# A change to a kernel

A Trainium2 kernel in raw Bass. Each change is traced through the code before it is run; then its result is given, and at the end why.

## The inputs

From the reference program:

~~~python
D_MODEL = 1024
BATCH = 1
SEQ = 256
DEPTH = 2
GRID_W = 64
Q_BLOCK = 128
EPS = 1e-6
MIN_FORGET = 1e-20
A_HEADS = 6
A_KV_HEADS = 2
A_GROUP = A_HEADS // A_KV_HEADS
A_HEAD_DIM = 64
A_AXIS_DIM = A_HEAD_DIM // 2
ROPE_THETA = 10000.0
A_WIDTH = A_HEADS * A_HEAD_DIM
A_KV_WIDTH = A_KV_HEADS * A_HEAD_DIM
B_HEADS = 4
B_HEAD_DIM = 48
B_V_DIM = 2 * B_HEAD_DIM
B_QK_WIDTH = B_HEADS * 2 * B_HEAD_DIM
B_WIDTH = B_HEADS * B_V_DIM
C_HEADS = 4
C_KEY_DIM = 64
C_VAL_DIM = 64
C_KEY_WIDTH = C_HEADS * C_KEY_DIM
C_VAL_WIDTH = C_HEADS * C_VAL_DIM
C_CHUNK = 16
D_MIX = A_WIDTH + B_WIDTH + C_VAL_WIDTH
IN_SPLITS = (A_WIDTH, A_KV_WIDTH, A_KV_WIDTH,
             B_QK_WIDTH, B_QK_WIDTH, B_WIDTH,
             C_KEY_WIDTH, C_KEY_WIDTH, C_KEY_WIDTH, C_VAL_WIDTH, C_VAL_WIDTH)
IN_COLS = A_WIDTH + 2 * A_KV_WIDTH + 2 * B_QK_WIDTH + B_WIDTH + 3 * C_KEY_WIDTH + 2 * C_VAL_WIDTH
D_FF = 2816
CONV_W = 3
HEAD_DIM = 64
D_MIX_2 = D_MODEL
D_FF_2 = 2752
NEG_INF = -1e30
def setup_inputs(seed=0):
    out = dict(first_inputs(seed))
    for name, value in second_inputs(seed + 1).items():
        if name != "x":
            out[name + "_2"] = value
    return out
def setup_inputs(seed=0):
    import zlib
    import numpy as np
    out = dict(_drawn_inputs(seed))
    spreads = {}
    factors = {'a_q_norm': 8.0,
     'a_k_norm': 8.0,
     'b_q_norm': 4.32,
     'b_k_norm': 4.499,
     'b_sub_norm': 4.035,
     'c_lb_logits': 3.246,
     'c_out_norm': 6.294,
     'conv_b': 3.641,
     'ev_conv_b_2': 4.69,
     'ev_ln_g_2': 3.803,
     'ev_ln_b_2': 22.419,
     'ev_q_norm_g_2': 8.0,
     'ev_k_norm_g_2': 8.0,
     'ev_sinks_2': 200.0,
     'od_q_norm_g_2': 8.0,
     'od_k_norm_g_2': 8.0,
     'od_pool_scale_2': 9.214}
    for name, (base, spread) in spreads.items():
        noise = np.random.default_rng([zlib.crc32(name.encode()), seed]).standard_normal(out[name].shape)
        drawn = base * np.exp(spread * noise) if base else spread * noise
        out[name] = __import__('jax').numpy.asarray(drawn.astype(out[name].dtype))
    for name, factor in factors.items():
        out[name] = (out[name] * factor).astype(out[name].dtype)
    return out
~~~

## The kernel

This version passes the check below. Parts that the changes do not touch are left out, as marked.

~~~python
import math
import numpy as np
P = 128
D = 1024
SEQ = 256
DC = D // P
FC = 22
KD = FC // 2
RING = 4
EPS = 1e-6
LOWEST = -3.0e38
PHASES = [("mix1", 0), ("ffn1", 0), ("mix1", 1), ("ffn1", 1), ("ffn2", 0), ("even", 0),
# ... lines 13 to 19 left out
PRM = {}
# ... lines 21 to 29 left out
ROW_LAM, ROW_SUB, ROW_CON, ROW_SINK, NROW = 0, 384, 384 + 768, 384 + 768 + 512, 384 + 768 + 512 + 8
# ... lines 31 to 35 left out
def shape_constants():
# ... lines 37 to 43 left out
    row, col = t // 64, t % 64
    half = 16
    inv = (np.float32(10000.0) ** (-np.arange(0, 32, 2, dtype=np.float32) / np.float32(32))).astype(np.float32)
    axis = (p % 64) // 32
# ... lines 48 to 67 left out
    def __init__(self, rows, d, bias, v, vw, chunk, base, cnt=None, sink=None, h=0):
        self.rows, self.d, self.bias, self.v, self.vw = rows, d, bias, v, vw
        self.chunk, self.base, self.cnt, self.sink, self.h = chunk, base, cnt, sink, h
def build_program(nc, xin, wa, wb, prm_d, row_d, const_d, bias_d, mask_d, pw_d, out):
# ... lines 72 to 75 left out
    ACT, ALU, AX = mybir.ActivationFunctionType, mybir.AluOpType, mybir.AxisListType
# ... lines 77 to 89 left out
    with ctx:
        def sb(name, shape, dt=f32, c=ctx):
            return c.enter_context(nc.sbuf_tensor(name, shape, dt))
        def sem(name):
            return ctx.enter_context(nc.semaphore(name))
# ... lines 95 to 101 left out
        mh, ml = mx[:, 0, :], mx[:, 1, :]
        prm = sb("prm", [P, NPRM])
        row = sb("row", [P, NROW])
# ... lines 105 to 114 left out
        eps = sb("eps", [P, 1])
        par = sb("par", [P, 32])
        small = sb("small", [P, 96])
# ... lines 118 to 122 left out
        tv = sb("tv", [P, 2, 1024])
# ... lines 124 to 132 left out
        gb = [ctx.enter_context(nc.psum_tensor(f"gb{n}", [P, 512], f32)) for n in range(4)]
        mb = [ctx.enter_context(nc.psum_tensor(f"mb{n}", [P, 512], f32)) for n in range(4)]
# ... lines 135 to 138 left out
        tmo = y[:, 7 * SEQ:12 * SEQ].rearrange("p (a b) -> p a b", a=2)
        tms = y[:, 0:5 * SEQ].rearrange("p (a b) -> p a b", a=2)
# ... lines 141 to 149 left out
        def mc(buf, c, n=1):
            return buf[:, c * SEQ:(c + n) * SEQ]
# ... lines 152 to 155 left out
        def view(ap, dims):
            return AP(ap.tensor, ap.offset, [list(ap.ap[0])] + dims)
# ... lines 158 to 180 left out
        OWN = {"mix1": ("rotated roped attn_copied mix_psum mix_sbuf gate_sigs gates_ready k_packed level_scores diag_copied level_copied totals q_up k_up stats "
                        "stats_log stats_rsd c_copied").split(),
               "even": "sigmoids diagonals operands taps_multiplied convolved ln_operand ln_sum ln_log ln_rsd ln_out ln_sig".split(), "odd": ["mix_psum", "pooled"]}
        M = {n: {w: sem(f"{k}{l}_{w}") for w in NAMES + OWN[k]}
             for n, (k, l) in enumerate(PHASES) if k in IN_UNITS}
        def norm_gain(n):
            kind, l = PHASES[n]
            return {"mix1": ("n1", 8 * l), "ffn1": ("nf", 8 * l), "even": ("n2", 8), "odd": ("n2", 32),
                    "ffn2": ("n2", 8 * (0, 2, 3, 5)[l % 4])}[kind]
        def qk_groups(kind, l):
            if kind == "mix1":
                return ([(0, [("aq", l), ("aq", l)], 64), (2, [("aq", l), ("ak", l)], 64)] +
                        [(M1_B + 2 * h, [("bq", l), ("bk", l)], 48) for h in range(4)])
            if kind == "even":
                return [(9, [("ek", 0), ("eq", 0)], 64), (11, [("eq", 0), ("eq", 0)], 64), (13, [("eq", 0)], 64)]
            return [(4 + 2 * c, [("oq", 0), ("ok", 0)], 64) for c in range(4)]
        V_GROUPS = {"mix1": [(M1_AV, 1, 0), (M1_CG, 2, 768), (M1_CV, 2, 512), (M1_BV, 2, 128), (M1_BV + 2, 1, 384)],
                    "even": [(8, 1, 0)], "odd": [(0, 2, 0), (2, 2, 256)]}
        def heads(kind):
            if kind == "mix1":
                return ([Head([(M1_AQ + h % 3, M1_AK, 64 * (h // 3))], 64, None, 64 * (h // 3), 64, h % 3, 64 * (h // 3))
                         for h in A_ORDER] +
                        [Head([(M1_B + 2 * h, M1_B + 2 * h + 1, 0), (M1_B + 2 * h, M1_B + 2 * h + 1, 64)], 48,
                              -(2.0 ** (-2.0 * (h + 1))) * 48 ** 0.5, 128 + 96 * h, 96, None, 0, h=h) for h in range(4)])
            if kind == "even":
                return [Head([(10 + c, 9, 64 * g)], 64, 1.0, 64 * g, 64, 4 + c, 64 * g, sink=c + 4 * g)
# ... lines 207 to 213 stand in the diff
        NL = len(LEVELS)
        W = {"mix1": [(1, "sqr", 0), (2, "sum", 0), (2, "norm", 0), (3, "sqr", 1), (4, "sum", 1), (4, "norm", 1),
                      (5, "rotate", 0), (5, "rope", 0), (6, "turn", 0), (7, "rotate", 1), (7, "rope", 1),
                      (9, "attn", 0), (10, "attn", 1), (11, "attn", 2), (12, "attn", 3), (13, "attn", 4), (13, "gates", 0),
                      (14, "attn", 5), (16, "level", 0), (17, "turn", 1), (17, "level", 1), (18, "turn", 2),
                      (18, "level", 2), (19, "level", 3), (19, "turn", 3), (20, "level", 4), (20, "turn", 4), (20, "sqr", 2),
# ... lines 220 to 228 stand in the diff
                      (7, "conv", 9), (8, "taps", 3), (8, "conv", 10), (8, "diag", 4), (9, "turn", 0), (9, "convolved", 0),
                      (9, "conv", 11), (9, "diag", 5), (10, "diag", 6), (11, "sqr", 0), (11, "diag", 7), (12, "sum", 0),
                      (12, "norm", 0), (12, "sqr", 1), (12, "taps", 4), (13, "attn", 0), (13, "sum", 1), (13, "norm", 1),
                      (13, "sqr", 2), (13, "taps", 5), (14, "attn", 1), (14, "sum", 2), (14, "norm", 2), (14, "attn", 2),
                      (14, "taps", 6), (14, "attn", 3), (14, "taps", 7), (14, "attn", 4), (14, "convolved", 1),
                      (14, "attn", 5), (14, "ln", 0), (14, "ln", 1), (14, "attn", 6), (14, "ln", 2), (14, "attn", 7),
                      (14, "attn", 8), (14, "kout", 0), (14, "ln", 3), (14, "attn", 9), (14, "ln", 4),
                      (14, "kout", 1), (14, "attn", 10), (14, "ln", 5), (14, "ksplit", 0), (14, "attn", 11), (14, "ksplit", 1)],
             "odd": [(2, "turn", 0), (4, "turn", 1), (5, "sqr", 0), (6, "sum", 0), (6, "norm", 0), (7, "sqr", 1), (8, "sum", 1),
                     (8, "norm", 1), (8, "attn", 0), (9, "sqr", 2), (9, "attn", 1), (10, "sum", 2), (10, "norm", 2),
                     (10, "attn", 2), (11, "sqr", 3), (11, "attn", 3), (12, "sum", 3), (12, "norm", 3), (12, "attn", 4),
# ... lines 240 to 252 stand in the diff
                if (w, k) == (what, t):
                    return n
                n += outputs(kind, w, k)
        BIASED = {k: [hd.bias is not None for hd in heads(k) for _ in hd.rows] for k in W}
        MISC = mb[2]
        def sums_of(o):
            return gb[o % 4][:, o // 4 * SEQ:(o // 4 + 1) * SEQ]
        INIT_STEP = 8
        def bank_of(kind, u):
            if kind == "even":
                return u % 3
            return u % 4 if kind != "mix1" or u < 13 else u % 2
        def taps_of(part):
            return range(8 * part, min(31, 8 * part + 8))
# ... lines 267 to 272 left out
        def group_of(kind, l, c):
            return max(g for g, (c0, _, _) in enumerate(qk_groups(kind, l)) if c0 <= c)
# ... lines 275 to 281 left out
        def _(sp):
            sp.dma_start(raw[:, 0, 0:DC * P], wa[0, :, :]).then_inc(s_raw[0], 16)
# ... lines 284 to 286 left out
            for i in range(1, RING):
                sp.dma_start(raw[:, i, 0:DC * P], wa[i, :, :]).then_inc(s_raw[i], 16)
                if i == 1:
                    sp.dma_start(con[:, :], const_d).then_inc(s_one, 16)
            sp.dma_start(row[:, :], AP(row_d.tensor, 0, [[0, P], [1, NROW]])).then_inc(s_con, 16)
# ... lines 292 to 328 left out
        def _(pool):
            steps = [0]
            def link(ins):
                steps[0] += 1
                ins.then_inc(s_pch, 1)
                pool.wait_ge(s_pch, steps[0])
            nc.gpsimd.memset(gs[:, :, :], 0.0).then_inc(s_eps, 1)
            nc.gpsimd.memset(eps[:, :], EPS).then_inc(s_eps, 1)
            def norm(n):
                for c in range(DC):
# ... lines 339 to 342 left out
                    else:
                        link(nc.gpsimd.tensor_tensor(sq[:, 0:SEQ], xc, xc, ALU.mult))
                        ins = nc.gpsimd.tensor_tensor(acc[:, :], acc[:, :], sq[:, 0:SEQ], ALU.add)
# ... lines 346 to 356 left out
            def key_level(m, b):
# ... lines 358 to 366 left out
                for hp in range(2):
                    kv = view(kk[:, hp, 0, 0:1], [[2 * w, nblk // 2], [SEQ + w, 2], [1, w]])
                    tot = view(src[:, 3 * hp + 1, 1:2], [[2, nblk // 2], [step - 1, 2], [0, w]])
                    ins = nc.gpsimd.tensor_tensor(kv, kv, tot, ALU.mult)
# ... lines 371 to 379 left out
            def pool_chunk(m, c, n):
# ... lines 381 to 389 left out
                p, sums = atf[:, c * SEQ:(c + 1) * SEQ], bufs[(c + 1) % 2]
# ... lines 391 to 393 left out
                nc.gpsimd.tensor_tensor(p, p, yc(12 + c), ALU.subtract).then_inc(m["pooled"], 1)
            for n, (kind, l) in enumerate(PHASES):
# ... lines 396 to 405 left out
                else:
                    F, G = F0[n], G0[n]
                    pool.wait_ge(s_rs, n + 1)
                    with pool.Fori(0, FC // 2) as it:
                        for j in range(2):
# ... lines 411 to 415 left out
                            part = ds(it * (2 * SEQ) + j * SEQ, SEQ)
                            pool.wait_ge(s_guh, it * 2 + (F + j + 1))
                            nc.gpsimd.tensor_tensor(gul[:, part], gu[:, j, :], guh[:, part].bitcast(f32),
                                                    ALU.subtract).then_inc(s_gul, 1)
        @block.scalar
        def _(act):
            def split(i, slot, nt, loaded):
# ... lines 423 to 425 left out
                nc.scalar.activation(wh[:, slot, 0:nt * P], raw[:, slot, 0:nt * P], ACT.Copy).then_inc(s_hi, 1)
# ... lines 427 to 429 left out
            def gain_hi(n, c):
                if n < NPH:
# ... lines 432 to 435 left out
                    if isinstance(c, int):
                        part, at0 = slice(c * SEQ, (c + 1) * SEQ), slice(g + c, g + c + 1)
                    else:
                        part, at0 = ds(c * SEQ, SEQ), ds(c + g, 1)
                    nc.scalar.activation(hh[:, part], x[:, part], ACT.Copy, scale=prm[:, at0]).then_inc(s_hh, 1)
            def roots():
                nc.scalar.preload_act_table_set("natural_log_exp_and_others")
            def norm(n):
                roots()
                act.wait_ge(s_ss, n + 1)
                nc.scalar.activation(rstd[:, :], MISC[:, 0:SEQ], ACT.Ln, bias=eps[:, 0:1], scale=1.0 / D).then_inc(s_lg, 1)
                act.wait_ge(s_lg, n + 1)
                nc.scalar.activation(rstd[:, :], rstd[:, :], ACT.Exp, scale=-0.5).then_inc(s_rs, 1)
# ... lines 449 to 481 left out
            def attention(m, kind, hs, t):
                if 3 <= t < len(hs) + 3:
# ... lines 484 to 487 left out
                    nc.scalar.activation(ptb[:, j % 2, :], mb[2][:, :], ACT.Copy).then_inc(m["probsT"], 1)
                if t < len(hs):
                    softmax_exp(m, hs, t)
                if 4 <= t < len(hs) + 4:
                    j = t - 4
                    h = hs[j]
                    if h.chunk is None:
                        act.wait_ge(m["attn_out"], j + 1)
                        nc.scalar.activation(tmo[:, :, 96 * h.h:96 * (h.h + 1)], pair(mb[3][:, :])[:, :, 0:96],
                                             ACT.Copy).then_inc(m["attn_copied"], 1)
                    elif j % 2 == 1:
                        act.wait_ge(m["attn_out"], j + 1)
                        half = (j // 2) % 2
                        nc.scalar.activation(mc(mh, h.chunk), mb[3][:, half * SEQ:(half + 1) * SEQ],
                                             ACT.Copy).then_inc(m["mix_hi"], 1)
            def do(what, g, m, n, kind, l):
                if what == "sum":
# ... lines 505 to 507 left out
                    nc.scalar.activation(sq[:, 0:w], MISC[:, 0:w], ACT.Ln, bias=eps[:, 0:1], scale=1.0 / d).then_inc(m["qk_log"], 1)
                    act.wait_ge(m["qk_log"], g + 1)
                    nc.scalar.activation(sq[:, 0:w], sq[:, 0:w], ACT.Exp, scale=-0.5).then_inc(m["qk_rsd"], 1)
                elif what == "turn":
                    _, w, at0 = V_GROUPS[kind][g]
                    act.wait_ge(m["v_transposed"], g + 1)
                    nc.scalar.activation(tv[:, :, at0:at0 + w * P], pair(MISC[:, :])[:, :, 0:w * P], ACT.Copy).then_inc(m["v_tokens"], 1)
                elif what == "attn":
# ... lines 516 to 520 left out
                elif what == "level":
                    if g == 0:
                        pack_keys(m, 1)
                        act.wait_ge(m["level_scores"], 1)
                        for b in range(2):
                            nc.scalar.activation(square_blocks(b), level_bank(gb[2 + b]), ACT.Copy).then_inc(m["diag_copied"], 1)
                    elif g < NL:
                        pack_keys(m, g + 1)
                    elif g == NL + 1:
                        act.wait_ge(m["level_scores"], NL + 2)
                        for b in range(2):
                            nc.scalar.activation(cross_blocks(b), level_bank(gb[2 + b]), ACT.Copy).then_inc(m["diag_copied"], 1)
# ... lines 533 to 546 stand in the diff
                    if g == 3:
                        roots()
                elif what == "diag":
                    if g >= 4:
                        act.wait_ge(m["taps_multiplied"], g - 3)
                    for k in taps_of(g % 4):
                        last = nc.scalar.activation(dg[:, k, :], ident, ACT.Copy, scale=col("ecw", 31 * (2 * (g // 4) + 1) + k))
                    last.then_inc(m["diagonals"], 1)
                elif what == "convolved":
                    c = 2 * g + 1
                    act.wait_ge(m["taps_multiplied"], 4 * g + 4)
                    nc.scalar.activation(yc(2 * c), gb[3][:, 0:SEQ], ACT.Identity, bias=col("ecb", c)).then_inc(m["convolved"], 1)
                elif what == "ln" and g == 2:
                    act.wait_ge(m["ln_sum"], 2)
                    nc.scalar.activation(rstd[:, :], MISC[:, 0:SEQ], ACT.Ln, bias=eps[:, 0:1], scale=1.0 / 512).then_inc(m["ln_log"], 1)
                    act.wait_ge(m["ln_log"], 1)
                    nc.scalar.activation(rstd[:, :], rstd[:, :], ACT.Exp, scale=-0.5).then_inc(m["ln_rsd"], 1)
                elif what == "ln" and g == 4:
                    for c in range(4):
                        act.wait_ge(m["ln_out"], c + 1)
                        nc.scalar.activation(yc(2 * c + 1), yc(2 * c), ACT.Silu, bias=col("lnb", c)).then_inc(m["ln_sig"], 1)
                    for c in range(4):
                        act.wait_ge(m["ln_sig"], c + 1)
                        nc.scalar.activation(mc(mh, c), yc(2 * c + 1), ACT.Copy).then_inc(m["mix_hi"], 1)
                elif what == "ksplit":
                    split_next(U0[n] + IN_UNITS[kind] + g + RING)
                elif what == "pool":
                    act.wait_ge(m["mix_psum"], g + 1)
                    nc.scalar.activation(mc(mh, 4 + g), MISC[:, 0:SEQ], ACT.Copy, scale=col("ps", g)).then_inc(m["mix_hi"], 1)
            def mixer(n, kind, l):
                m, nin = M[n], IN_UNITS[kind]
                for u in range(nin + 1):
                    if u < nin:
                        split_next(U0[n] + u + RING)
                    if n == 0 and u == INIT_STEP:
                        act.wait_ge(s_ini, 1)
                        nc.scalar.activation(par[:, 8:16], par[:, 0:8], ACT.Exp).then_inc(s_inie, 1)
# ... lines 584 to 591 left out
            def feed_forward(n, kind, l):
                F, C, U, conv = F0[n], G0[n], U0[n], kind == "ffn1"
                def up(it, j, last, both=False):
# ... lines 595 to 603 left out
                    if both:
                        act.wait_ge(s_pe, i + 1)
                        nc.scalar.activation(low[0:HALF, j, 0, :], gb[2 * j][0:HALF, SEQ:2 * SEQ], ACT.Copy).then_inc(s_gl, 1)
                        nc.scalar.activation(low[HALF:P, j, 1, :], gb[2 * j][HALF:P, SEQ:2 * SEQ], ACT.Copy).then_inc(s_vl, 1)
# ... lines 608 to 611 left out
                        nc.scalar.activation(guh[:, ds(it * (2 * SEQ) + j * SEQ, SEQ)], gu[:, j, :], ACT.Copy).then_inc(s_guh, 1)
                        return
                    if not conv:
                        act.wait_ge(s_pe, i + 1)
                        nc.scalar.activation(low[:, j, 0, :], gb[2 * j][:, SEQ:2 * SEQ], ACT.Copy).then_inc(s_gl, 1)
# ... lines 617 to 619 left out
                    if conv:
                        nc.scalar.activation(tap[:, j, :], gate, ACT.Identity,
                                             bias=prm[:, ds(it * 2 + (PRM["cb"] + l * FC + j), 1)],
                                             scale=prm[:, ds(it * 2 + (PRM["cw"] + (3 * l + 1) * FC + j), 1)]).then_inc(s_tap, 1)
# ... lines 624 to 630 left out
                    nc.scalar.activation(low[:, j, 1, :], gb[2 * j + 1][:, SEQ:2 * SEQ], ACT.Copy).then_inc(s_vl, 1)
                    ahead(1)
                    act.wait_ge(s_gu, p + 1)
                    nc.scalar.activation(guh[:, ds(it * (2 * SEQ) + j * SEQ, SEQ)], gu[:, j, :], ACT.Copy).then_inc(s_guh, 1)
# ... lines 635 to 669 left out
            for c in range(DC):
                nc.scalar.activation(mc(atf, c), mc(x, c), ACT.Square).then_inc(s_sqx, 1)
# ... lines 672 to 680 left out
        def _(dve):
            steps = [0]
            def link(ins):
                steps[0] += 1
                ins.then_inc(s_dch, 1)
                dve.wait_ge(s_dch, steps[0])
# ... lines 687 to 690 left out
            def split(i, slot, nt):
                dve.wait_ge(s_hi, i + 1)
                nc.vector.tensor_tensor(wl[:, slot, 0:nt * P], raw[:, slot, 0:nt * P], wh[:, slot, 0:nt * P].bitcast(f32),
                                        ALU.subtract).then_inc(s_lo, 1)
# ... lines 695 to 697 left out
            def gain_lo(n, c):
                if n < NPH:
# ... lines 700 to 702 left out
                    if isinstance(c, int):
                        part, at0 = slice(c * SEQ, (c + 1) * SEQ), slice(g + c, g + c + 1)
                    else:
                        part, at0 = ds(c * SEQ, SEQ), ds(c + g, 1)
                    nc.vector.scalar_tensor_tensor(out=hl[:, part], in0=x[:, part], scalar=prm[:, at0],
                                                   in1=hh[:, part].bitcast(f32), op0=ALU.mult, op1=ALU.subtract).then_inc(s_hl, 1)
            def start_values():
# ... lines 710 to 720 left out
                nc.vector.reduce_sum(par[:, 4:8], prod, axis=AX.X).then_inc(s_ini, 1)
# ... lines 722 to 741 left out
            def head_norm(m, g, kind, l):
                c, gains, _ = qk_groups(kind, l)[g]
                dve.wait_ge(m["qk_rsd"], g + 1)
                for k, (name, at0) in enumerate(gains):
                    gain = col(name, at0) if name != "bq" else bqs[:, 4 * l + (c - M1_B) // 2:4 * l + (c - M1_B) // 2 + 1]
                    ins = nc.vector.scalar_tensor_tensor(out=yc(c + k), in0=yc(c + k), scalar=gain,
# ... lines 748 to 797 left out
            def layer_norm(m, g):
# ... lines 799 to 811 left out
                elif g == 5:
                    done = before("even", "ln", 4)
                    for c in range(4):
                        dve.wait_ge(m["mix_hi"], done + c + 1)
                        nc.vector.tensor_tensor(mc(ml, c), yc(2 * c + 1), mc(mh, c).bitcast(f32), ALU.subtract).then_inc(m["mix_lo"], 1)
            def row_max(m, hs, t):
                h = hs[t]
                for k in range(len(h.rows)):
# ... lines 820 to 822 left out
                    s, scale = mb[r % 2][:, :], h.d ** -0.5
# ... lines 824 to 834 left out
                    if h.sink is not None:
                        link(nc.vector.tensor_scalar(small[:, 16 + o:18 + o], small[:, 16 + o:18 + o], scale,
                                                     row[:, ROW_SINK + h.sink:ROW_SINK + h.sink + 1], ALU.mult, ALU.max))
                        scale = 1.0
                    nc.vector.tensor_scalar(small[:, o:o + 2], small[:, 16 + o:18 + o], -scale, None, ALU.mult).then_inc(m["maxima"], 1)
            def normalise(m, hs, t, l):
# ... lines 841 to 843 left out
                sums = small[:, 8 + o:8 + o + 2 * nr]
# ... lines 845 to 869 left out
            def level(m, v):
# ... lines 871 to 875 left out
                for k in range(2):
                    nc.vector.copy_predicated(square_blocks(k), view(msk[:, b, 0:1], [[0, 2], [0, 2], [1, P]]),
                                              level_bank(gb[2 + k])).then_inc(m["level_copied"], 1)
                if b >= 1:
                    dve.wait_ge(m["totals"], b)
                for hp in range(2):
                    qv = view(qq[:, hp, 0, 0:1], [[2 * w, nblk // 2], [SEQ + w, 2], [1, w]])
                    tot = view(src[:, 3 * hp, 1:2], [[2, nblk // 2], [src.shape[-1] - 1, 2], [0, w]])
                    ins = nc.vector.tensor_tensor(qv, qv, tot, ALU.mult)
                ins.then_inc(m["q_up"], 1)
            def attention(m, kind, hs, t, l):
                if t < len(hs):
                    row_max(m, hs, t)
                if 1 <= t <= len(hs):
                    normalise(m, hs, t - 1, l)
                if outputs(kind, "attn", t):
                    j = (t - 4) // 2
                    c = hs[t - 4].chunk
# ... lines 894 to 930 stand in the diff
                elif what == "rope":
                    rope(m, g)
                elif what == "gates":
                    gates(m, l)
                elif what == "conv":
                    convolve(m, g // 4, g % 4)
                elif what == "operand":
                    operand_of(m, g)
                elif what == "attn":
# ... lines 940 to 947 stand in the diff
                    split_next(U0[n] + IN_UNITS[kind] + g + RING)
                elif what == "pool":
                    dve.wait_ge(m["mix_hi"], before(kind, "pool", g) + 1)
                    nc.vector.scalar_tensor_tensor(out=mc(ml, 4 + g), in0=MISC[:, 0:SEQ], scalar=col("ps", g),
                                                   in1=mc(mh, 4 + g).bitcast(f32), op0=ALU.mult, op1=ALU.subtract).then_inc(m["mix_lo"], 1)
            def mixer(n, kind, l):
                m, nin = M[n], IN_UNITS[kind]
                dve.wait_ge(s_tab, T0[n])
                for u in range(nin + 1):
                    if u < nin:
                        dve.wait_ge(s_pe, U0[n] + u + 1)
                        nc.vector.tensor_tensor(yc(u), gb[bank_of(kind, u)][:, 0:SEQ], rstd[:, :], ALU.mult).then_inc(s_y, 1)
# ... lines 960 to 964 left out
                for r in range(placed(kind, "ksplit"), LATE):
# ... lines 966 to 978 left out
            def feed_forward(n, kind, l):
                F, C, U, conv = F0[n], G0[n], U0[n], kind == "ffn1"
                def up(it, j, last, both=False):
# ... lines 982 to 989 left out
                    if both:
                        gate, t = gs[0:HALF, j, 1:SEQ + 1], tap[0:HALF, j, :]
                        dve.wait_ge(s_gl, it * 2 + (B0[n] + j + 1))
                        nc.vector.tensor_tensor(gate, gb[2 * j][0:HALF, 0:SEQ], low[0:HALF, j, 0, :], ALU.add).then_inc(s_gadd, 1)
# ... lines 994 to 1005 left out
                    if not conv:
                        dve.wait_ge(s_gl, it * 2 + (B0[n] + j + 1))
                        nc.vector.tensor_tensor(gate, gb[2 * j][:, 0:SEQ], low[:, j, 0, :], ALU.add).then_inc(s_gadd, 1)
# ... lines 1009 to 1011 left out
                    else:
                        dve.wait_ge(s_pe, i + 1)
                        nc.vector.tensor_tensor(gate, gb[2 * j][:, 0:SEQ], rstd[:, :], ALU.mult).then_inc(s_gs, 1)
# ... lines 1015 to 1079 left out
        def _(pe):
# ... lines 1081 to 1131 left out
            def level(m, v, n):
# ... lines 1133 to 1145 left out
                for i in range(2):
                    for h in range(4):
                        hp, b0 = h // 2, 64 * (h % 2)
                        part = slice(b0, b0 + 64)
# ... lines 1150 to 1164 left out
            def scores(m, kind, l, hs, t):
# ... lines 1166 to 1169 left out
                for k, (qc, kc_, b0) in enumerate(hs[t].rows):
                    r = row0(hs, t) + k
                    part = slice(b0, b0 + hs[t].d)
# ... lines 1173 to 1188 left out
            def attend(m, kind, hs, t):
                h = hs[t]
                groups = V_GROUPS[kind]
                pe.wait_ge(m["v_tokens"], 1 if kind == "mix1" and h.chunk is not None else len(groups))
                pe.wait_ge(m["probsT"], t + 1)
                pt = ptb[:, t % 2, :]
                if h.chunk is None:
                    if h.h == 0:
                        pe.wait_ge(m["mix_lo"], 3)
                    else:
                        pe.wait_ge(m["attn_copied"], h.h)
# ... lines 1200 to 1203 left out
                else:
                    j = t // 2
                    if j >= 1 and t % 2 == 0:
                        pe.wait_ge(m["mix_lo"], before(kind, "attn", 2 * j + 3) + 1)
# ... lines 1208 to 1211 left out
            def do(what, g, m, n, kind, l):
# ... lines 1213 to 1221 left out
                elif what == "turn":
# ... lines 1223 to 1227 left out
                    for cc in range(w):
                        for tile in range(2):
                            last = nc.tensor.transpose(MISC[:, tile * SEQ + cc * P:tile * SEQ + (cc + 1) * P],
                                                       y[:, (c + cc) * SEQ + tile * P:(c + cc) * SEQ + (tile + 1) * P], ident)
                    last.then_inc(m["v_transposed"], 1)
                elif what == "attn":
# ... lines 1234 to 1242 left out
                elif what == "cout":
# ... lines 1244 to 1246 left out
                    for tile in range(2):
                        for h in range(4):
                            for s in range(2):
                                last = nc.tensor.matmul(gb[2][:, tile * SEQ + 64 * h:tile * SEQ + 64 * (h + 1)],
                                                        at[:, s, h, tile * P:(tile + 1) * P], tv[:, s, 512 + 64 * h:512 + 64 * (h + 1)],
# ... lines 1252 to 1264 stand in the diff
                    c = g // 4
                    pe.wait_ge(m["operands"], c + 1)
                    pe.wait_ge(m["diagonals"], g + 1)
                    if g == 4:
                        pe.wait_ge(m["convolved"], 1)
                    for k in taps_of(g % 4):
                        last = nc.tensor.matmul(gb[3][:, 0:SEQ], dg[:, k, :], operand[c][:, k:k + SEQ], start=k == 0, stop=k == 30)
# ... lines 1272 to 1285 left out
                elif what == "kout":
                    out_rows(m, n, kind, g)
                elif what == "pool":
                    pe.wait_ge(m["pooled"], g + 1)
                    take_misc(m["mix_lo"], before(kind, "pool", g) + 1)
                    nc.tensor.matmul(MISC[:, 0:SEQ], poolw[:, g, :], atf[:, g * SEQ:(g + 1) * SEQ], start=True,
# ... lines 1292 to 1298 stand in the diff
                bank = sums_of(o)
                nc.tensor.matmul(bank, a, mc(mh, c), start=r == 0 and o < 4, stop=False, skip_group_check=True)
                nc.tensor.matmul(bank, a, mc(ml, c), start=False, stop=False, skip_group_check=True)
                return nc.tensor.matmul(bank, b, mc(mh, c), start=False, stop=r == DC - 1, skip_group_check=True)
            def out_rows(m, n, kind, r):
                operands_of(m, n, kind, r)
                if r == 0:
                    pe.wait_ge(s_y, Y0[n] + IN_UNITS[kind])
                    if kind == "mix1":
                        pe.wait_ge(m["c_copied"], 1)
# ... lines 1309 to 1337 left out
            def feed_forward(n, kind, l):
                F, U = F0[n], U0[n]
                def up(it, j, first, units=2):
                    for k in range(units):
# ... lines 1342 to 1347 left out
                        slot, bank = (U + 2 * j + k) % RING, gb[2 * j + k]
# ... lines 1349 to 1379 left out
def units_of(w):
    k, n = w.shape
    return w.reshape(k // P, P, n // P, P).transpose(2, 1, 0, 3).reshape(n // P, P, k)
# ... lines 1383 to 1392 left out
def row_units(w, order):
    return w.reshape(DC, P, D)[order]
# ... lines 1395 to 1400 left out
def kernel(**inputs):
# ... lines 1402 to 1406 left out
    def m1_columns(w):
        c = np.split(w, np.cumsum([384, 128, 128, 384, 384, 384, 256, 256, 256, 256]), axis=1)
        aq, ak, av, bq, bk, bv, cq, cf, cb, cv, cg = c
        aq = aq.reshape(D, 2, 3, 64).transpose(0, 2, 1, 3).reshape(D, 384)
        bq, bk = (pad_to(t.reshape(D, 8, 48), 64, 2).reshape(D, 512) for t in (bq, bk))
        bqk = np.stack([bq.reshape(D, 4, P), bk.reshape(D, 4, P)], 2).reshape(D, 1024)
        return np.concatenate([aq, ak, av, cq, cf, cb, cg, cv, bv, bqk], 1)
    def m1_rows(w):
        return np.concatenate([w[:384].reshape(2, 3, 64, D).transpose(1, 0, 2, 3).reshape(384, D), w[384:]], 0)
    def ev_columns(w):
        val, gate, q, k, v = np.split(w, np.cumsum([512, 512, 512, 128]), axis=1)
# ... lines 1418 to 1420 left out
    def od_columns(w):
        q, k, v, u = np.split(w, 4, axis=1)
        qk = np.stack([q.reshape(D, 4, P), k.reshape(D, 4, P)], 2).reshape(D, 1024)
        return np.concatenate([v, qk, u], 1)
    def ev_rows(w):
        return np.concatenate([w[:512], w[512:].reshape(2, 4, 64, D).transpose(1, 0, 2, 3).reshape(512, D)], 0)
# ... lines 1427 to 1433 stand in the diff
            wa += [units_of(od_columns(a["od_w_in_2"][0])), row_units(a["od_w_out_2"][0], [0, 4, 1, 5, 6, 2, 7, 3])]
        elif kind == "ffn1":
            wa.append(up_units(a["w_up"][l][:, :ff], a["w_up"][l][:, ff:]))
            wb.append(down_units(a["w_down"][l]))
        else:
            i, j = l // 2, l % 2
            wa.append(up_units(a["ffn_w_gate_2"][i, j], a["ffn_w_up_2"][i, j]))
# ... lines 1441 to 1454 left out
    row = np.concatenate([a["b_lambda"].ravel(), a["b_sub_norm"].ravel(), a["c_out_norm"].ravel(), a["ev_sinks_2"].ravel()])
    const, bias, mask = shape_constants()
# ... lines 1457 to 1469 left out
~~~

## The check

Each version is built for the chip and then run in the instruction-level simulator with its race detector on. The run must end, and the outputs must be finite and agree with the reference within bounds. A version can fail by a data race, a semaphore race, a deadlock, NaN or inf, wrong values, a read of memory that it has not written, or a refusal by the build. The simulator fills memory that was never written with NaN and refuses most reads of bytes that still belong to an earlier tile.

## Change 1, to the kernel above

~~~diff
--- before.py
+++ after.py
@@ -207,7 +207,7 @@
                         for c in range(4) for g in range(2)]
             return [Head([(4 + 2 * (h // 2), 5 + 2 * (h // 2), 64 * (h % 2))], 64, 1.0, 64 * h, 64, h // 2, 64 * (h % 2), cnt=True)
                     for h in range(8)]
-        OUT_CHUNKS = {"mix1": [0, 1, 2, 3, 4, 5, 6, 7], "even": [4, 5, 6, 0, 1, 2, 3, 7], "odd": [0, 4, 1, 5, 6, 2, 7, 3]}
+        OUT_CHUNKS = {"mix1": [0, 1, 2, 6, 7, 3, 4, 5], "even": [4, 5, 6, 0, 1, 2, 3, 7], "odd": [0, 4, 1, 5, 6, 2, 7, 3]}
         LATE = DC - 3
         def row0(hs, t):
             return sum(len(h.rows) for h in hs[:t])
@@ -220,9 +220,9 @@
                       (21, "level", 5), (21, "sum", 2), (21, "norm", 2), (22, "level", 6), (22, "sqr", 3), (23, "level", 7),
                       (23, "sum", 3), (23, "attn", 6), (23, "norm", 3), (24, "level", 8), (24, "sqr", 4), (25, "sum", 4),
                       (25, "norm", 4), (25, "attn", 7), (25, "sqr", 5), (26, "cout", 0), (26, "sum", 5), (26, "norm", 5)] +
-                     [(26, "attn", t) for t in range(8, 12)] +
-                     [(26, "kout", 0), (26, "attn", 12), (26, "attn", 13), (26, "ksplit", 0), (26, "kout", 1), (26, "kout", 2),
-                      (26, "post", 0)],
+                     [(26, "attn", 8), (26, "stats", 0), (26, "attn", 9), (26, "scale", 0), (26, "attn", 10), (26, "post", 0),
+                      (26, "kout", 0), (26, "attn", 11), (26, "kout", 1), (26, "attn", 12), (26, "ksplit", 0), (26, "kout", 2),
+                      (26, "attn", 13), (26, "stats", 1), (26, "scale", 1), (26, "kout", 3), (26, "kout", 4), (26, "post", 1)],
              "even": [(1, "sig", 0), (1, "diag", 0), (2, "conv", 0), (2, "diag", 1), (3, "sig", 1), (3, "operand", 0),
                       (3, "conv", 1), (3, "diag", 2), (4, "conv", 2), (4, "diag", 3), (5, "sig", 2), (5, "taps", 0),
                       (5, "conv", 3), (6, "taps", 1), (6, "conv", 8), (7, "sig", 3), (7, "taps", 2), (7, "operand", 1),
@@ -240,13 +240,16 @@
                      (13, "attn", 5), (14, "attn", 6), (14, "pool", 0), (15, "attn", 7), (15, "pool", 1), (16, "attn", 8),
                      (16, "kout", 0), (16, "pool", 2), (16, "attn", 9), (16, "kout", 1), (16, "pool", 3), (16, "ksplit", 0),
                      (16, "attn", 10), (16, "kout", 2), (16, "ksplit", 1), (16, "attn", 11), (16, "ksplit", 2)]}
+        POST = [((384, 640, 64), [(gb[0], 6, 2)]), ((0, 384, 96), [(mb[0], 3, 2), (mb[1], 5, 1)])]
         def outputs(kind, what, t):
             if what == "attn":
                 hs = heads(kind)
                 return 1 if 4 <= t < len(hs) + 4 and hs[t - 4].chunk is not None and t % 2 == 1 else 0
             if what == "ln":
                 return 4 if t == 4 else 0
-            return {"post": 3, "pool": 1}.get(what, 0)
+            if what == "post":
+                return len(POST[t][1])
+            return {"pool": 1}.get(what, 0)
         def before(kind, what, t):
             n = 0
             for _, w, k in W[kind]:
@@ -533,14 +536,17 @@
                 elif what == "cout":
                     act.wait_ge(m["mix_psum"], 1)
                     nc.scalar.activation(tmo[:, :, 384:640], pair(gb[2][:, :]), ACT.Copy).then_inc(m["c_copied"], 1)
+                elif what == "stats":
+                    part = slice(72, 80) if g == 0 else slice(64, 72)
+                    act.wait_ge(m["stats"], g + 1)
+                    nc.scalar.activation(small[:, part], small[:, part.start - 16:part.stop - 16], ACT.Ln,
+                                         bias=eps[:, 0:1]).then_inc(m["stats_log"], 1)
+                    act.wait_ge(m["stats_log"], g + 1)
+                    nc.scalar.activation(small[:, part], small[:, part], ACT.Exp, scale=-0.5).then_inc(m["stats_rsd"], 1)
                 elif what == "post":
-                    act.wait_ge(m["stats"], 1)
-                    nc.scalar.activation(small[:, 64:80], small[:, 48:64], ACT.Ln, bias=eps[:, 0:1]).then_inc(m["stats_log"], 1)
-                    act.wait_ge(m["stats_log"], 1)
-                    nc.scalar.activation(small[:, 64:80], small[:, 64:80], ACT.Exp, scale=-0.5).then_inc(m["stats_rsd"], 1)
-                    for k, (c, w) in enumerate([(3, 2), (5, 2), (7, 1)]):
-                        act.wait_ge(m["mix_psum"], k + 2)
-                        nc.scalar.activation(mc(mh, c, w), mb[(0, 1, 3)[k]][:, 0:w * SEQ], ACT.Copy).then_inc(m["mix_hi"], 1)
+                    for k, (bank, c, w) in enumerate(POST[g][1]):
+                        act.wait_ge(m["mix_psum"], 2 + g + k)
+                        nc.scalar.activation(mc(mh, c, w), bank[:, 0:w * SEQ], ACT.Copy).then_inc(m["mix_hi"], 1)
                 elif what == "sig":
                     act.wait_ge(s_y, Y0[n] + 2 * g + 2)
                     nc.scalar.activation(yc(2 * g + 1), yc(2 * g + 1), ACT.Sigmoid).then_inc(m["sigmoids"], 1)
@@ -894,37 +900,46 @@
                     dve.wait_ge(m["mix_hi"], before(kind, "attn", t) + 1)
                     nc.vector.tensor_tensor(mc(ml, c), mb[3][:, (j % 2) * SEQ:(j % 2 + 1) * SEQ],
                                             mc(mh, c).bitcast(f32), ALU.subtract).then_inc(m["mix_lo"], 1)
-            def out_norms(m, l):
-                dve.wait_ge(m["c_copied"], 1)
-                dve.wait_ge(m["attn_copied"], 4)
-                link(nc.vector.tensor_tensor(tms, tmo, tmo, ALU.mult))
-                rb = small[:, 48:56].rearrange("p (a b) -> p a b", a=2)
-                rc = small[:, 56:64].rearrange("p (a b) -> p a b", a=2)
+            def out_stats(m, g):
+                if g == 0:
+                    dve.wait_ge(m["c_copied"], 1)
+                else:
+                    dve.wait_ge(m["attn_copied"], 4)
+                a, b, d = POST[g][0]
+                link(nc.vector.tensor_tensor(tms[:, :, a:b], tmo[:, :, a:b], tmo[:, :, a:b], ALU.mult))
+                sums = small[:, 56:64] if g == 0 else small[:, 48:56]
                 for tile in range(2):
-                    nc.vector.reduce_sum(rb[:, tile, :], tms[:, tile, 0:384].rearrange("p (h d) -> p h d", h=4), axis=AX.X)
-                    last = nc.vector.reduce_sum(rc[:, tile, :], tms[:, tile, 384:640].rearrange("p (h d) -> p h d", h=4), axis=AX.X)
+                    last = nc.vector.reduce_sum(sums[:, 4 * tile:4 * tile + 4],
+                                                tms[:, tile, a:b].rearrange("p (h d) -> p h d", h=4), axis=AX.X)
                 link(last)
-                nc.vector.tensor_scalar(small[:, 48:56], small[:, 48:56], 1.0 / 96, None, ALU.mult)
-                nc.vector.tensor_scalar(small[:, 56:64], small[:, 56:64], 1.0 / 64, None, ALU.mult).then_inc(m["stats"], 1)
-                dve.wait_ge(m["stats_rsd"], 1)
+                nc.vector.tensor_scalar(sums, sums, 1.0 / d, None, ALU.mult).then_inc(m["stats"], 1)
+            def out_norms(m, g, l):
+                a, b, d = POST[g][0]
+                s0 = 72 if g == 0 else 64
+                dve.wait_ge(m["stats_rsd"], g + 1)
+                for tile in range(2):
+                    pv = tmo[:, tile, a:b].rearrange("p (h d) -> p h d", h=4)
+                    last = nc.vector.tensor_tensor(pv, pv, view(small[:, s0 + 4 * tile:s0 + 4 * tile + 1], [[1, 4], [0, d]]), ALU.mult)
+                link(last)
                 keep = 1.0 - (0.8 - 0.6 * math.exp(-0.3 * l))
                 for tile in range(2):
-                    for part, w, s0 in ((tmo[:, tile, 0:384], 96, 64 + 4 * tile), (tmo[:, tile, 384:640], 64, 72 + 4 * tile)):
-                        pv = part.rearrange("p (h d) -> p h d", h=4)
-                        last = nc.vector.tensor_tensor(pv, pv, view(small[:, s0:s0 + 1], [[1, 4], [0, w]]), ALU.mult)
-                link(last)
-                for tile in range(2):
-                    b, c = tmo[:, tile, 0:384], tmo[:, tile, 384:640]
-                    nc.vector.scalar_tensor_tensor(out=b, in0=b, scalar=keep, in1=row[:, ROW_SUB + 384 * l:ROW_SUB + 384 * (l + 1)],
-                                                   op0=ALU.mult, op1=ALU.mult)
-                    last = nc.vector.tensor_tensor(c, c, row[:, ROW_CON + 256 * l:ROW_CON + 256 * (l + 1)], ALU.mult)
-                link(last)
-                nc.vector.tensor_tensor(tmo[:, :, 384:640], tmo[:, :, 384:640], tv[:, :, 768:1024], ALU.mult).then_inc(m["mix_sbuf"], 1)
-                done = before("mix1", "post", 0)
-                for g, (c, w) in enumerate([(3, 2), (5, 2), (7, 1)]):
-                    dve.wait_ge(m["mix_hi"], done + g + 1)
-                    nc.vector.tensor_tensor(mc(ml, c, w), mb[(0, 1, 3)[g]][:, 0:w * SEQ],
-                                            mc(mh, c, w).bitcast(f32), ALU.subtract).then_inc(m["mix_lo"], 1)
+                    o = tmo[:, tile, a:b]
+                    if g == 0:
+                        last = nc.vector.tensor_tensor(o, o, row[:, ROW_CON + 256 * l:ROW_CON + 256 * (l + 1)], ALU.mult)
+                    else:
+                        last = nc.vector.scalar_tensor_tensor(out=o, in0=o, scalar=keep,
+                                                              in1=row[:, ROW_SUB + 384 * l:ROW_SUB + 384 * (l + 1)],
+                                                              op0=ALU.mult, op1=ALU.mult)
+                if g == 0:
+                    link(last)
+                    last = nc.vector.tensor_tensor(tmo[:, :, a:b], tmo[:, :, a:b], tv[:, :, 768:1024], ALU.mult)
+                last.then_inc(m["mix_sbuf"], 1)
+            def out_lows(m, g):
+                done = before("mix1", "post", g)
+                for k, (bank, c, w) in enumerate(POST[g][1]):
+                    dve.wait_ge(m["mix_hi"], done + k + 1)
+                    nc.vector.tensor_tensor(mc(ml, c, w), bank[:, 0:w * SEQ], mc(mh, c, w).bitcast(f32),
+                                            ALU.subtract).then_inc(m["mix_lo"], 1)
             def do(what, g, m, n, kind, l):
                 if what == "norm":
                     head_norm(m, g, kind, l)
@@ -940,8 +955,12 @@
                     attention(m, kind, heads(kind), g, l)
                 elif what == "level" and 1 <= g <= NL:
                     level(m, g)
+                elif what == "stats":
+                    out_stats(m, g)
+                elif what == "scale":
+                    out_norms(m, g, l)
                 elif what == "post":
-                    out_norms(m, l)
+                    out_lows(m, g)
                 elif what == "ln":
                     layer_norm(m, g)
                 elif what == "ksplit":
@@ -1252,13 +1271,13 @@
                                                         start=s == 0, stop=s == 1)
                     last.then_inc(m["mix_psum"], 1)
                 elif what == "post":
-                    pe.wait_ge(m["mix_sbuf"], 1)
+                    pe.wait_ge(m["mix_sbuf"], g + 1)
                     pe.wait_ge(s_y, Y0[n] + IN_UNITS[kind])
-                    for k, (c, w) in enumerate([(3, 2), (5, 2), (7, 1)]):
+                    for bank, c, w in POST[g][1]:
                         for cc in range(w):
                             for tile in range(2):
                                 at0 = (c - 3 + cc) * P
-                                last = nc.tensor.transpose(mb[(0, 1, 3)[k]][:, cc * SEQ + tile * P:cc * SEQ + (tile + 1) * P],
+                                last = nc.tensor.transpose(bank[:, cc * SEQ + tile * P:cc * SEQ + (tile + 1) * P],
                                                            tmo[:, tile, at0:at0 + P], ident)
                         last.then_inc(m["mix_psum"], 1)
                 elif what == "taps":
@@ -1292,7 +1311,7 @@
                                      stop=True).then_inc(m["mix_psum"], 1)
             def operands_of(m, n, kind, r):
                 pe.wait_ge(s_lo, U0[n] + IN_UNITS[kind] + r + 1)
-                pe.wait_ge(m["mix_lo"], (4, 4, 5, 5, 6)[r - 3] if kind == "mix1" and r >= 3 else r + 1)
+                pe.wait_ge(m["mix_lo"], (4, 4, 4, 4, 4, 5, 5, 6)[r] if kind == "mix1" else r + 1)
             def out_block(n, kind, r, o):
                 c, slot = OUT_CHUNKS[kind][r], (U0[n] + IN_UNITS[kind] + r) % RING
                 a, b = wh[:, slot, o * P:(o + 1) * P], wl[:, slot, o * P:(o + 1) * P]
@@ -1427,7 +1446,7 @@
     wa, wb = [], []
     for kind, l in PHASES:
         if kind == "mix1":
-            wa += [units_of(m1_columns(a["w_in"][l])), row_units(m1_rows(a["w_out"][l]), [0, 1, 2, 3, 4, 5, 6, 7])]
+            wa += [units_of(m1_columns(a["w_in"][l])), row_units(m1_rows(a["w_out"][l]), [0, 1, 2, 6, 7, 3, 4, 5])]
         elif kind == "even":
             wa += [units_of(ev_columns(a["ev_w_in_2"][0])), row_units(ev_rows(a["ev_w_out_2"][0]), [4, 5, 6, 0, 1, 2, 3, 7])]
         elif kind == "odd":
~~~

### Trace

1. Hunks in order.
- `OUT_CHUNKS["mix1"]` becomes `[0, 1, 2, 6, 7, 3, 4, 5]`.
- The `W["mix1"]` tail gets `stats 0/1`, `scale 0/1`, `post 0/1` and `kout 0..4`.
- A table `POST` appears: part 0 is tmo 384:640 into gb[0], chunks 6-7; part 1 is tmo 0:384 into mb[0] (chunks 3-4) and mb[1] (chunk 5). `outputs("post", t)` returns 1, then 2.
- ACT: `stats` does Ln/Exp on small 72:80 or 64:72; `post` copies POST banks to `mh`.
- DVE: `out_norms` splits into `out_stats`, `out_norms` and `out_lows`, plus dispatch.
- PE: `post` waits `mix_sbuf >= g + 1` and transposes into POST banks; `operands_of` has a new mix_lo table.
- Host: `row_units` for mix1 is permuted.

2. Chunks and weights. The host order and `OUT_CHUNKS` are both `[0,1,2,6,7,3,4,5]`, so weight unit r meets activation chunk `OUT_CHUNKS[r]`. In `post`, `at0 = (c - 3 + cc) * P`. For c=6 this gives 384 and 512, the C columns. For c=3 it gives 0 and 128; for c=5 it gives 256. All 640 columns are covered once.

3. mix_hi and mix_lo counts. `heads("mix1")` has six A heads with chunks and four B heads with `None`, so attn outputs fall at t=5, 7, 9. Post 0 follows attn 9, so `before("mix1","post",0)` is 3, and `before(...,1)` is 4. DVE waits mix_hi 4 for post 0, then 5 and 6 for post 1. mix_lo therefore reaches 4 with chunks 6-7, 5 with 3-4, 6 with 5. The table `(4,4,4,4,4,5,5,6)`: r=0..2 are chunks 0-2 (3 would do), r=3,4 are chunks 6,7 (4), r=5,6 are chunks 3,4 (5), r=7 is chunk 5 (6). Each wait covers its operand. The total stays 6.

4. mix_psum: cout gives 1, post 0 gives 2, post 1 gives 3 and 4. ACT waits `2 + g + k`: 2, then 3, 4. `attend` for h.h == 0 waits mix_lo 3; both that and the later 4 come from the in-order DVE queue. The B attend waits are in terms of attn_copied and are untouched.

5. Does gb[0] collide with the output sums? `sums_of(0)` and `sums_of(4)` live in gb[0]. Post 0 transposes fill its 512 columns after waiting for `s_y, Y0[n] + IN_UNITS[kind]`, so every projection read is over. ACT reads it before mix_hi 4, DVE reads it after that and before mix_lo 4. PE `kout 0` waits `operands_of(r=0)` = mix_lo 4 before writing gb[0]. The old table's r + 1 = 1 would have allowed an overlap; the new 4 closes it. Its start on o=0 clears the bank's bits, as the Trainium skill's PSUM page describes, so stale transposed data are overwritten, and o=4 overwrites under clear bits.

6. mb[0] and mb[1] in post 1 were score banks. Their last scores are for head 9. PE waits mix_sbuf 2, which follows `attn_copied >= 4` in `out_stats(1)`; that copy needs attend(9), which waits `probsT`, which needs the softmax of head 9. Both readers are behind it. The later sums are in gb, so kout 3-4 do not meet these banks. mb[3] is no longer written by post; its last reader is the attn_copied 4 copy.

7. Early scratch. `tms` is y columns 0:1280, chunks 0-4; stats 0 writes 384:640 and 1024:1280 after DVE attn 8. By the column order in `m1_columns`, chunks 0-3 are aq/ak and 4 is av. A scores end with head 5, whose row_max DVE has already passed; av was turned at `turn 0`. B scores use chunks from 18 (3+1+1+2+2+2+2+2+3). Thus head 9's scores do not read the overwritten bytes. `tmo` C columns are written by ACT before `c_copied`, which stats 0 waits for. ACT's later B copies write tmo columns 96*h.h up to 384, disjoint from the C part.

8. The gate product reads tv 768:1024. Turn 1 writes them on ACT before the c_copied activation; ScalarE is a strict FIFO in the Trainium skill, and c_copied is attached to the later activation. The removed wait on c_copied for g=1 is not needed, since part 1 touches only 0:384.

9. Small columns. Sums 56:64 lead to roots 72:80 for C, and 48:56 to 64:72 for B; `part.start - 16` gives exactly those. `s0` matches. Stats 0 and scale 0 now interleave with attn 9 and 10. The printed attention columns are o, 8+o and 16+o; parts of `normalise` are left out, so any higher columns it uses cannot be checked.

10. Neighbours on DVE: square, `link`, two reduces, `link(last)`, scale, stats increment. In-place products are followed by `link(last)` before the row gains, and for C a further link before the gate. For g=1 `last` after the gains raises mix_sbuf; tile 0's product is earlier in the same FIFO. `[[1, 4], [0, d]]` matches the `h=4` view, and 384/4=96, 256/4=64. `keep` applies only to part 1.

11. Deadlock? PE: attn 10, post 0, kout 0, attn 11. Post 0 needs DVE scale 0, which precedes DVE attn 10 and needs ACT stats 0, which precedes ACT attn 9. ACT stats 0 needs DVE stats 0 just after DVE attn 8. DVE attn 9 needs mix_hi 3 from ACT attn 9, which comes after ACT stats 0 and needs no scale. ACT post 0 needs PE post 0; DVE post 0 needs ACT post 0; kout 0 needs DVE post 0. No edge points back.

12. Ring. Units IN..IN+3 are split in the input loop; kout 4 uses unit IN+4, produced by ksplit 0, which reuses kout 0's slot. ksplit 0 stands after kout 1 and before kout 4 in W, and ACT and DVE reach it without needing kout 3 or 4. Placed kout count 5 equals `LATE`. PE's tail loop is left out; a loop from the placed count to LATE would be empty, leaving r=5..7.

13. ACT tables: stats uses Ln and Exp, and the preloaded `natural_log_exp_and_others` holds both, as the Trainium skill states. The names `stats` and `scale` match no printed branch on PE, and `scale` none on ACT, so those steps do nothing there.

14. Weighing. Every printed count, bank handover and scratch lifetime closes. The riskiest access is post 0 in gb[0] against kout 0, closed by mix_lo 4. What remains is unseen: `normalise`'s columns and the PE tail. The forecast is a pass.

Verdict before the run: it passes the check (chance of passing: 83 in 100).

### Result

The version passed the check. It also gave the right result on a Trainium2 chip.

## Why change 1 passed

A near version failed with a data race:

~~~text
PsumBankConflict: PSUM bank conflict (core 0): Activation READ(gb0) and the earlier PE WRITE(gb0) both use PSUM bank 0, partitions 0-31, and nothing orders them: the earlier instruction is PE instruction #847 and engine Activation is only synchronized with PE instructions through #832.
Prior Instruction I-8562 :  PE Matmult out=[dt.float32@gb0_set+256:[[512, 128], [1, 256]]] in=[dt.float32r@mx_set:[[4096, 128], [1, 256]], dt.float32r@wl_set+3328:[[5632, 128], [1, 128]]] start_tensor_calc=False stop_tensor_calc=False tile_size=(128, 128) tile_position=(0, 0) 
[cut]
~~~

From that version to this one:

~~~diff
--- before.py
+++ after.py
@@ -1312,5 +1312,5 @@
             def operands_of(m, n, kind, r):
                 pe.wait_ge(s_lo, U0[n] + IN_UNITS[kind] + r + 1)
-                pe.wait_ge(m["mix_lo"], (4, 4, 5, 5, 6)[r - 3] if kind == "mix1" and r >= 3 else r + 1)
+                pe.wait_ge(m["mix_lo"], (4, 4, 4, 4, 4, 5, 5, 6)[r] if kind == "mix1" else r + 1)
             def out_block(n, kind, r, o):
                 c, slot = OUT_CHUNKS[kind][r], (U0[n] + IN_UNITS[kind] + r) % RING
~~~

The easiest place to break is gb[0]. Part 0 of `POST` now puts C-norm transposes there, `sums_of(0)` and `sums_of(4)` use the same bank, and `kout 0` follows `post 0` on PE. ACT and then DVE must read the transposes before the first output matmul.

`(4, 4, 4, 4, 4, 5, 5, 6)[r]` orders this. The `before` count for post 0 is 3, so the fourth mix_lo increment is the one in `out_lows` after its read of gb[0], which itself waits for ACT's copy through mix_hi.

The near version made r = 0 wait for `r + 1`, that is 1, which an earlier attention chunk had already met. The named matmul writes `gb0_set+256`, which is `sums_of(4)`. It multiplies mh chunk 0 by low weights, so it is r = 0, o = 4. PE #847 lies 15 past #832; five output blocks of three matmuls fit that if #832 is the last transpose (likely). The ACT read is likely the post 0 copy.

The rule is the message's, and the PSUM skill page agrees: two engines may not use one bank and quadrant unordered. DVE's read of gb[0] was exposed too (not run).

The trace in hindsight. The forecast was right, and by the right cause: step 5 named gb[0], the old count of 1 and the new 4.

Step 3's "3 would do" is false for r = 0. The operands need only 1, 2 and 3, but a third mix_lo comes from attn 9, before post 0's readers of gb[0], so r = 0 needs 4. Step 5 in effect corrects it.

The other recounts hold: 18 chunks before B, mix_hi 3 and 4, and `LATE` 5.

Step 9 on `normalise`, step 12 on the tail loop and step 13 on PE dispatch rested partly on left-out lines; the pass shows no fault there.

To carry over. When a PSUM bank gets a new temporary use just before an accumulation begins in it, check that the first accumulating matmul waits for the last reader of the temporary, and not only for its own operands.
